# A change to a kernel

A Trainium2 kernel in Tile. Each change is traced through the code before it is run; then its result is given, and at the end why.

## The inputs

From the reference program:

~~~python
D_MODEL = 1024
BATCH = 1
SEQ = 1024
DEPTH = 1
DEC_BATCH = 8
DEC_SEQ = 8
PAST_LEN = 2048
PAGE_SIZE = 128
N_HEADS = 8
Q_LORA = 384
KV_LORA = 256
NOPE_DIM = 128
ROPE_DIM = 64
V_DIM = D_MODEL // N_HEADS
D_CONV = D_MODEL
CONV_W = 3
D_FF = 4 * D_MODEL
Q_BLOCK = 128
ROPE_THETA = 10000.0
EPS = 1e-6
ATTN_SCALE = (NOPE_DIM + ROPE_DIM) ** -0.5
IN_SPLITS = (Q_LORA, Q_LORA + KV_LORA, Q_LORA + KV_LORA + ROPE_DIM,
             Q_LORA + KV_LORA + ROPE_DIM + D_CONV,
             Q_LORA + KV_LORA + ROPE_DIM + 2 * D_CONV,
             Q_LORA + KV_LORA + ROPE_DIM + 3 * D_CONV)
D_IN = Q_LORA + KV_LORA + ROPE_DIM + 3 * D_CONV + 2 * D_MODEL
kernel_name = "hybrid_mla_shortconv_adaln_decoder_step"
_drawn_inputs = setup_inputs
def setup_inputs(seed: int = 0) -> dict:
    key = jax.random.key(seed)
    ks = jax.random.split(key, 24)
    n_pages = PAST_LEN // PAGE_SIZE
    n_used = DEC_BATCH * n_pages
    n_pool = (n_used * 5) // 4
    f32 = jnp.float32
    nrm = lambda k, s, sc: jax.random.normal(k, s, f32) * sc
    page_table = jax.random.permutation(ks[0], n_pool)[:n_used].reshape(DEC_BATCH, n_pages).astype(jnp.int32)
    return {
        "x_prompt": nrm(ks[1], (BATCH, SEQ, D_MODEL), 1.0),
        "x_sample": nrm(ks[2], (DEC_BATCH, DEC_SEQ, D_MODEL), 1.0),
        "cache_ckv": nrm(ks[3], (DEPTH, n_pool, PAGE_SIZE, KV_LORA), 1.0),
        "cache_krope": nrm(ks[4], (DEPTH, n_pool, PAGE_SIZE, ROPE_DIM), 1.0),
        "state_conv": nrm(ks[5], (DEPTH, DEC_BATCH, CONV_W - 1, D_CONV), 0.5),
        "page_table": page_table,
        "c_prompt": nrm(ks[6], (BATCH, D_MODEL), 1.0),
        "c_sample": nrm(ks[7], (DEC_BATCH, D_MODEL), 1.0),
        "w_ada": nrm(ks[8], (DEPTH, D_MODEL, 6 * D_MODEL), 0.5 * D_MODEL ** -0.5),
        "b_ada": nrm(ks[9], (DEPTH, 6 * D_MODEL), 0.02),
        "g_attn": 1.0 + nrm(ks[10], (DEPTH, D_MODEL), 0.02),
        "w_in": nrm(ks[11], (DEPTH, D_MODEL, D_IN), D_MODEL ** -0.5),
        "g_q": 1.0 + nrm(ks[12], (DEPTH, Q_LORA), 0.02),
        "w_q_b": nrm(ks[13], (DEPTH, Q_LORA, N_HEADS * (NOPE_DIM + ROPE_DIM)), Q_LORA ** -0.5),
        "g_kv": 1.0 + nrm(ks[14], (DEPTH, KV_LORA), 0.02),
        "w_kv_b": nrm(ks[15], (DEPTH, KV_LORA, N_HEADS * (NOPE_DIM + V_DIM)), KV_LORA ** -0.5),
        "conv_w": nrm(ks[16], (DEPTH, CONV_W, D_CONV), CONV_W ** -0.5),
        "w_o": nrm(ks[17], (DEPTH, D_MODEL, D_MODEL), D_MODEL ** -0.5),
        "g_mlp": 1.0 + nrm(ks[18], (DEPTH, D_MODEL), 0.02),
        "w_1": nrm(ks[19], (DEPTH, D_MODEL, D_FF), D_MODEL ** -0.5),
        "w_2": nrm(ks[20], (DEPTH, D_FF, D_MODEL), D_FF ** -0.5),
        "g_final": 1.0 + nrm(ks[21], (D_MODEL,), 0.02),
    }
def setup_inputs(seed=0):
    import zlib
    import numpy as np
    out = dict(_drawn_inputs(seed))
    spreads = {}
    factors = {'cache_ckv': 8.0,
     'cache_krope': 8.0,
     'g_q': 8.0,
     'w_q_b': 3.474,
     'g_kv': 2.911,
     'g_mlp': 6.673,
     'g_final': 7.713,
     'state_conv': 2.679}
    for name, (base, spread) in spreads.items():
        noise = np.random.default_rng([zlib.crc32(name.encode()), seed]).standard_normal(out[name].shape)
        drawn = base * np.exp(spread * noise) if base else spread * noise
        out[name] = __import__('jax').numpy.asarray(drawn.astype(out[name].dtype))
    for name, factor in factors.items():
        out[name] = (out[name] * factor).astype(out[name].dtype)
    return out
~~~

## The kernel

This version passes the check below. Parts that the changes do not touch are left out, as marked.

~~~python
from contextlib import ExitStack
import concourse.bass as bass
import concourse.tile as tile
from concourse import mybir
from concourse._compat import with_exitstack
from concourse.masks import make_identity
F32 = mybir.dt.float32
F32R = mybir.dt.float32r
I32 = mybir.dt.int32
AF = mybir.ActivationFunctionType
ALU = mybir.AluOpType
AX = mybir.AxisListType
PSUM = bass.MemoryType.PSUM
DRAM = bass.MemoryType.DRAM
P = 128
D = 1024
KT = D // P
TP = 1024
NSEQ = 8
NTOK = 8
NS = NSEQ * NTOK
T = TP + NS
CH = [(0, 364), (364, 362), (726, 362)]
NH = 8
QL = 384
CL = 256
FF = 4096
NPG = 16
PAST = 2048
NEWK = PAST + NS
EPS = 1e-6
SCALE = (128 + 64) ** -0.5
PG = 2
BK, BV = 3, 3
NB = 12
XL, XS = (0, 1), (2, 3)
RQ, RD = 2.5, 3.8
C_GA, C_GM, C_GF, C_GQ, C_GKV, C_CW, C_BADA = 0, 8, 16, 24, 27, 29, 53
NCV = 101
@with_exitstack
def hybrid_step(ctx, tc, xT, cT, wada, cvec, win, wqbs, wqn, wqr, wuk, wuv, wukT, wo, w1, w2,
                ktab, ntab, state, ptab, ropeT, ropeS, triM, decM,
                yT, ckvT, krT, convT):
    nc = tc.nc
    def pool(**k):
        if k.get("space") != DRAM:
            k["reuse_waits"] = "tile"
        return tc.tile_pool(**k)
    def scope():
        return ctx.enter_context(ExitStack())
    const = ctx.enter_context(pool(name="const", bufs=1))
    dram = ctx.enter_context(pool(name="dram", bufs=1, space=DRAM))
    def bc(ap, n):
        return ap.unsqueeze(len(ap.shape)).broadcast_to(list(ap.shape) + [n])
    def f(ap):
        return ap.bitcast(F32)
    def split(h, l, src, eng=None):
        nc.scalar.copy(h, src)
        (eng or nc.vector).tensor_tensor(l, src, f(h), ALU.subtract)
    def seqs(ap):
        return ap.rearrange("p (b t) -> p b t", t=NTOK)
    cv = const.tile([P, NCV], F32, name="cv")
    cin = const.tile([P, KT, 10], F32, name="cin")
    nc.sync.dma_start(cin, cT)
    nc.scalar.preload_act_table_set("natural_log_exp_and_others")
    ident = const.tile([P, P], F32, name="ident")
    make_identity(nc, ident)
    ones = const.tile([P, P], F32R, name="ones")
    nc.vector.memset(f(ones), 1.0)
    epsq = const.tile([P, 1], F32, name="epsq")
    nc.vector.memset(epsq, EPS)
    mod = const.tile([P, 24, 2, 10], F32, name="mod")
    cl = const.tile([P, KT, 64], F32R, name="cl")
    A1 = const.tile([P, KT, 10], F32, name="A1")
    A2 = const.tile([P, KT, 10], F32, name="A2")
    ga_d = dram.tile([NH, P, T], F32, name="ga_d")
    gbc_d = dram.tile([NH, P, T], F32, name="gbc_d")
    qa_d = dram.tile([P, 3, TP], F32, name="qa_d")
    ckv_d = dram.tile([P, 2, TP], F32, name="ckv_d")
    kr_d = dram.tile([P, TP], F32, name="kr_d")
    mg_d = dram.tile([NH, P, T], F32, name="mg_d")
    def load_w(wp, src, n=1024, eng=None):
        raw = wp.tile([P, 1024], F32, name="raw", tag="raw", bufs=2)
        nc.sync.dma_start(raw[:, :n], src)
        h = wp.tile([P, 1024], F32R, name="wh", tag="wh")
        l = wp.tile([P, 1024], F32R, name="wl", tag="wl")
        split(h[:, :n], l[:, :n], raw[:, :n], eng)
        return h, l
    def ones_sum(ps, ssum, wk, n):
        sh = wk.tile([P, 364], F32R, name="ssh", tag="ssh")
        sl = wk.tile([P, 364], F32R, name="ssl", tag="ssl")
        split(sh[:, :n], sl[:, :n], ssum)
        nc.tensor.matmul(ps[:, :n], ones, sh[:, :n], start=True, stop=False)
        nc.tensor.matmul(ps[:, :n], ones, sl[:, :n], start=False, stop=True)
    def rsqrt(r, ps, wk, n, C):
        y = wk.tile([P, 364], F32, name="rsy", tag="rsy")
        t = wk.tile([P, 364], F32, name="rst", tag="rst")
        nc.scalar.activation(y[:, :n], ps[:, :n], AF.Ln, bias=epsq, scale=1.0 / C)
        nc.scalar.activation(y[:, :n], y[:, :n], AF.Exp, scale=-0.5)
        nc.scalar.activation(t[:, :n], y[:, :n], AF.Square)
        nc.vector.scalar_tensor_tensor(t[:, :n], ps[:, :n], C * EPS, t[:, :n], ALU.add, ALU.mult)
        nc.vector.tensor_scalar(t[:, :n], t[:, :n], -0.5 / C, 1.5, ALU.mult, ALU.add)
        nc.vector.tensor_tensor(r, y[:, :n], t[:, :n], ALU.mult)
    def ada_load(wp, blk, eng=None):
        hs = []
        for q in range(2):
            h, l = load_w(wp, wada[blk, :, q * 1024:(q + 1) * 1024], 1024, eng if q else None)
            hs.append((h.rearrange("p (k n) -> p k n", k=4), l.rearrange("p (k n) -> p k n", k=4)))
        return hs
    def ada_mm(wk, mm, hs):
        ps = mm()
        i = 0
        for q in range(2):
            for k in range(4):
                for w in hs[q]:
                    nc.tensor.matmul(ps[:64, :256], cl[:, q * 4 + k, :], w[:, k, :],
                                     start=(i == 0), stop=(i == 15))
                    i += 1
        lo = wk.tile([10, 256], F32, name="adl", tag="adl", bufs=1)
        md = wk.tile([10, 256], F32, name="adm", tag="adm", bufs=1)
        nc.scalar.copy(lo, ps[32:42, :256])
        nc.vector.tensor_tensor(md, ps[0:10, :256], lo, ALU.add)
        return md
    def ada_fin(mm, blk, md):
        pt = mm()
        for s in range(2):
            nc.tensor.transpose(pt[:, s * 10:s * 10 + 10], md[:, s * P:(s + 1) * P], ident[:10, :10])
        b = cv[:, C_BADA + 2 * blk:C_BADA + 2 * blk + 2]
        nc.vector.tensor_tensor(mod[:, blk], pt[:, :20].rearrange("p (s c) -> p s c", s=2), bc(b, 10), ALU.add)
    def mod_split(uh, ul, x, r, A, B, c0, n, t, wk, pl=False):
        e = min(c0 + n, TP) - c0
        w = t[:, :e]
        nc.vector.scalar_tensor_tensor(w, x[:, :e], A[:, 0:1], r[:, :e], ALU.mult, ALU.mult)
        if pl:
            nc.scalar.activation(w, w, AF.Identity, bias=B[:, 0:1])
            split(uh[:, :e], ul[:, :e], w, nc.gpsimd)
        else:
            nc.scalar.activation(uh[:, :e], w, AF.Identity, bias=B[:, 0:1])
            nc.vector.scalar_tensor_tensor(ul[:, :e], w, B[:, 0:1], f(uh[:, :e]), ALU.add, ALU.subtract)
        if c0 + n > TP:
            s = wk.tile([P, NS], F32, name="mss", tag="mss")
            tt = nc.gpsimd.tensor_tensor
            tt(s, x[:, e:n], r[:, e:n], ALU.mult)
            tt(seqs(s), seqs(s), bc(A[:, 1:9], NTOK), ALU.mult)
            tt(seqs(s), seqs(s), bc(B[:, 1:9], NTOK), ALU.add)
            nc.scalar.copy(uh[:, e:n], s)
            tt(ul[:, e:n], s, f(uh[:, e:n]), ALU.subtract)
    uh, ul = [], []
    def ch_of(t, c0, n):
        return t[c0] if isinstance(t, dict) else t[:, c0:c0 + n]
    def mmk(ps, n, w, c0, k):
        a, b = w[0][:, k * P:(k + 1) * P], w[1][:, k * P:(k + 1) * P]
        h, l = ch_of(uh[k], c0, n), ch_of(ul[k], c0, n)
        nc.tensor.matmul(ps[:, :n], a, h, start=(k == 0), stop=False)
        nc.tensor.matmul(ps[:, :n], a, l, start=False, stop=False)
        nc.tensor.matmul(ps[:, :n], b, h, start=False, stop=(k == KT - 1))
    def mm24(ps, n, w, c0):
        for k in range(KT):
            mmk(ps, n, w, c0, k)
    pb = scope()
    upool = pb.enter_context(pool(name="upool", bufs=1))
    for k in range(KT):
        uh.append(upool.tile([P, T], F32R, name=f"uh{k}"))
        ul.append(upool.tile([P, T], F32R, name=f"ul{k}"))
    psm = pb.enter_context(pool(name="psm", bufs=4, space=PSUM))
    psx = pb.enter_context(pool(name="psx", bufs=1, space=PSUM, side="right"))
    wp = pb.enter_context(pool(name="wp", bufs=3))
    wk = pb.enter_context(pool(name="wk", bufs=2))
    gw = pb.enter_context(pool(name="gw", bufs=1))
    pdc = scope()
    dc = pdc.enter_context(pool(name="dc", bufs=1, side="right"))
    def mm():
        return psm.tile([P, 512], F32, name="mm", tag="mm")
    def aux(tag):
        return psx.tile([P, 512], F32, name=tag, tag=tag)
    turns = {}
    def rot(*tags):
        turns[tags] = turns.get(tags, -1) + 1
        return aux(tags[turns[tags] % len(tags)])
    convs = wk.tile([P, NH, 9, 2], F32, name="convs", bufs=1)
    qs = dc.tile([P, 3, P], F32R, name="qs")
    kch = dc.tile([P, 2, NS], F32R, name="kch")
    kcl = dc.tile([P, 2, NS], F32R, name="kcl")
    krs = dc.tile([P, NS], F32R, name="krs")
    natn_h = dc.tile([P, CL], F32R, name="natn_h")
    natn_l = dc.tile([P, CL], F32R, name="natn_l")
    pa = scope()
    wka = pa.enter_context(pool(name="wka", bufs=1))
    px = scope()
    xp = px.enter_context(pool(name="xp", bufs=1))
    r1 = gw.tile([P, T], F32, name="r1", tag="cg")
    ssum = gw.tile([P, T], F32, name="ssum", tag="bz")
    xk = []
    for k in range(KT):
        x = gw.tile([P, T], F32, name="x7", tag="z") if k == KT - 1 else xp.tile([P, T], F32, name=f"x{k}")
        nc.sync.dma_start(x[:, :CH[0][1]], xT[:, k, :CH[0][1]])
        xk.append(x)
    nc.sync.dma_start(cv, cvec)
    qraw = dc.tile([P, 2, 1024], F32, name="qraw", tag="QLt")
    raws = [qraw[:, 0], qraw[:, 1], dc.tile([P, 1024], F32, name="raw2", tag="QRt"),
            xp.tile([P, 1024], F32, name="raw3")]
    hl0 = dc.tile([P, 1024], F32R, name="wah", tag="OLh"), dc.tile([P, 1024], F32R, name="wal", tag="OLl")
    hls = [hl0, (uh[7], ul[7]), (uh[6], ul[6]), (uh[5], ul[5])]
    hq = {}
    def half(i):
        if i == 11:
            hls[3] = [gw.tile([P, 1024], F32R, name="w11", tag=t) for t in ("vb", "bz")]
        hl = hls[i % 4 if i < 14 else 17 - i if i == 14 else 0]
        h, l = (t[:, :1024] for t in hl)
        hq[-1] = nc.sync.dma_start(raws[i % 4], wada[i // 2, :, (i % 2) * 1024:(i % 2) * 1024 + 1024])
        split(h, l, raws[i % 4], nc.gpsimd if i % 2 else None)
        hq[i] = h.rearrange("p (k n) -> p k n", k=4), l.rearrange("p (k n) -> p k n", k=4)
    def rms_cols(dst, pt, wk, parts, n, C):
        st = list(range(0, n - P, P)) + [n - P]
        nb = len(st)
        for b, c in enumerate(st):
            for i, s in enumerate(parts):
                nc.tensor.matmul(pt[:, b:b + 1], s[:, c:c + P], f(ones)[:, :1], start=(i == 0), stop=(i == len(parts) - 1))
        y = wk.tile([P, 2, 9], F32, name="rcy", tag="rcy")
        r, t = y[:, 0, :nb], y[:, 1, :nb]
        nc.scalar.activation(r, pt[:, :nb], AF.Ln, bias=epsq, scale=1.0 / C)
        nc.scalar.activation(r, r, AF.Exp, scale=-0.5)
        nc.vector.tensor_tensor(t, r, r, ALU.mult)
        nc.vector.scalar_tensor_tensor(t, pt[:, :nb], C * EPS, t, ALU.add, ALU.mult)
        nc.vector.tensor_scalar(t, t, -0.5 / C, 1.5, ALU.mult, ALU.add)
        nc.vector.tensor_tensor(r, r, t, ALU.mult)
        for b, c in enumerate(st):
            e = 0 if b < nb - 1 else st[b - 1] + P - c
            dg = wk.tile([P, P], F32, name="rcd", tag="rcd", bufs=2)
            nc.vector.tensor_scalar(dg, ident, r[:, b:b + 1], None, ALU.mult)
            nc.tensor.matmul(dst(c + e, P - e), f(ones), dg[:, e:], start=True, stop=True)
    sg = gw.tile([P, KT, 10], F32, name="sg", tag="sgx", bufs=2)
    nc.scalar.activation(sg, cin, AF.Exp, scale=-1.0)
    nc.vector.tensor_scalar(sg, sg, 1.0, None, ALU.add)
    nc.vector.reciprocal(sg, sg)
    nc.vector.tensor_tensor(sg, sg, cin, ALU.mult)
# ... lines 237 to 241 left out
    sq = gw.tile([P, T], F32, name="sq", tag="vb")
    def x_stats(ci, pr, pt):
        c0, n = CH[ci]
        a = slice(c0, c0 + n)
        for k in range(KT):
            if k == 0:
                nc.scalar.activation(ssum[:, a], xk[k][:, a], AF.Square)
            else:
                nc.scalar.activation(sq[:, a], xk[k][:, a], AF.Square)
                nc.vector.tensor_tensor(ssum[:, a], ssum[:, a], sq[:, a], ALU.add)
        rms_cols(lambda c, w: pr[:, c:c + w], pt, wka, [ssum[:, a]], n, D)
        nc.scalar.copy(r1[:, a], pr[:, :n])
    def x_mod(ci, k):
        c0, n = CH[ci]
        a = slice(c0, c0 + n)
        x = xk[k][:, a]
        mod_split(uh[k][:, a], ul[k][:, a], x, r1[:, a], A1[:, k], mod[:, k, 1], c0, n, x, wk)
        for w, ps in zip(wq, accs[ci]):
            mmk(ps, n, w, c0, k)
# ... lines 261 to 263 left out
    for k in range(KT):
# ... lines 265 to 269 left out
        if k == KT - 2:
            half(15)
        if k in XL:
            ci = XL.index(k) + 1
            c0, n = CH[ci]
            with tc.issue_after(hq[-1].ins):
# ... lines 276 to 279 left out
        x_mod(0, k)
        if k in XS:
            x_stats(XS.index(k) + 1, aux("S"), aux("tp"))
        while XS[0] <= k and done[1] <= k:
            x_mod(1, done[1])
            done[1] += 1
# ... lines 286 to 291 left out
    rt = xp.tile([P, 2, T], F32, name="rt")
    nc.sync.dma_start(rt, ropeT)
    qa = xp.tile([P, 3, T], F32, name="qa")
    kv = xp.tile([P, 2, T], F32, name="kv")
    rows = {}
    def low_norm(dst, row, n_t, C, gcol):
        for c0, n in CH:
            ps = aux("o")
            ones_sum(ps, row[:, c0:c0 + n], wka, n)
            r = wka.tile([P, 364], F32, name="lr", tag="lr")
            rsqrt(r[:, :n], ps, wka, n, C)
            for j in range(n_t):
                nc.vector.scalar_tensor_tensor(dst[:, j, c0:c0 + n], dst[:, j, c0:c0 + n],
                                               cv[:, gcol + j:gcol + j + 1], r[:, :n], ALU.mult, ALU.mult)
    def low_part(kind, j, c0, n, ps):
        dst = (qa, kv)[kind]
        if (j, c0) == (0, 0):
            rows[kind] = gw.tile([P, T], F32, name="lsum", tag=("bz", "cg")[kind])
        row = rows[kind]
        nc.vector.tensor_copy(dst[:, j, c0:c0 + n], ps[:, :n])
        if j == 0:
            nc.scalar.activation(row[:, c0:c0 + n], ps[:, :n], AF.Square)
        else:
            sq = wka.tile([P, 364], F32, name="lsq", tag="lsq")
            nc.scalar.activation(sq[:, :n], ps[:, :n], AF.Square)
            nc.gpsimd.tensor_tensor(row[:, c0:c0 + n], row[:, c0:c0 + n], sq[:, :n], ALU.add)
    def low_tile(kind, j, w):
        for c0, n in CH:
            ps = mm()
            mm24(ps, n, w, c0)
            low_part(kind, j, c0, n, ps)
# ... lines 323 to 333 left out
    kr = gw.tile([P, T], F32, name="kr", tag="z")
# ... lines 335 to 355 left out
    QLt = dc.tile([P, 2, 4, 2, 2, 64], F32R, name="QLt", tag="QLt")
    QRt = dc.tile([P, 4, 2, 2, 64], F32R, name="QRt", tag="QRt")
    pti = dc.tile([P, NSEQ * NPG], I32, name="pti")
    nc.gpsimd.dma_start(pti, ptab.broadcast_to([P, NSEQ * NPG]))
    pid = dc.tile([P, 1], I32, name="pid")
# ... lines 361 to 363 left out
    dm = dc.tile([P, 4, NS], F32, name="dm")
    nc.sync.dma_start(dm, decM)
    st = wk.tile([P, NH, NSEQ, 2], F32, name="st", bufs=1)
    nc.sync.dma_start(st, state)
    ptn = dc.tile([P, 4, 64], F32R, name="ptn")
    nc.vector.memset(f(ptn), 0.0)
    OLh = dc.tile([P, 2, NH, NSEQ, NTOK], F32R, name="OLh", tag="OLh")
    OLl = dc.tile([P, 2, NH, NSEQ, NTOK], F32R, name="OLl", tag="OLl")
    ms = wk.tile([P, NH, NS], F32, name="ms", bufs=1)
    def score_add(dst, ps, s, n):
        lo = wk.tile([P, 256], F32, name="dlo", tag="qlo")
        a = slice(s * 64, s * 64 + 64)
        b = slice(64 - s * 64, 128 - s * 64)
        nc.scalar.copy(lo[a, :n], ps[b, :n])
        nc.vector.tensor_tensor(dst[a], ps[a, :n], lo[a, :n], ALU.add)
    pq = scope()
    qp = pq.enter_context(pool(name="qp", bufs=1))
    def queries():
        qt = qp.tile([64, 1536], F32, name="qt")
        rs = qp.tile([64, 2, 32], F32, name="rs")
# ... lines 384 to 394 left out
        qd = qp.tile([64, NH, 2, 64], F32, name="qd")
# ... lines 396 to 398 left out
        ta = qp.tile([64, NH, 32], F32, name="ta")
        tb = qp.tile([64, NH, 32], F32, name="tb")
# ... lines 401 to 404 left out
        ta = qp.tile([64, NH, 32], F32, name="ta2")
        tb = qp.tile([64, NH, 32], F32, name="tb2")
# ... lines 407 to 410 left out
        def put(dst, ps):
            src = ps.rearrange("p (h j s t) -> p s j h t", h=NH, s=2, t=NTOK)
            for s in range(2):
                for j in range(4):
                    hd = dst[:, j, s, s].rearrange("p (h t) -> p h t", t=NTOK)
                    ld = dst[:, j, s, 1 - s].rearrange("p (h t) -> p h t", t=NTOK)
                    split(hd, ld, src[:, s, j])
# ... lines 418 to 420 left out
        qnh = qp.tile([P, 512], F32R, name="qnh")
        qnl = qp.tile([P, 512], F32R, name="qnl")
# ... lines 423 to 447 left out
    NG_ = NPG // PG
    def gather(dst, tab, i):
        nc.gpsimd.indirect_dma_start(out=dst, out_offset=None, in_=tab,
                                     in_offset=bass.IndirectOffsetOnAxis(ap=pti[:, i:i + 1], axis=0))
    def load_k(j, s, g):
        raw = ds.tile([P, PG, 384], F32, name="kraw", tag="kraw", bufs=BK)
        for i in range(PG):
            gather(raw[:, i], ktab, (2 * j + s) * NPG + g * PG + i)
        kh = ds.tile([P, PG, 384], F32R, name="kh", tag="kh", bufs=2)
        kl = ds.tile([P, PG, 256], F32R, name="kl", tag="kl", bufs=2)
        nc.scalar.copy(kh, raw)
        nc.vector.tensor_tensor(kl, raw[:, :, :256], f(kh[:, :, :256]), ALU.subtract)
        nc.vector.tensor_tensor(kh[64:, :, 256:], raw[64:, :, 256:], f(kh[64:, :, 256:]), ALU.subtract)
        return kh, kl
    def load_v(j, s, g):
        raw = ds.tile([P, PG, CL], F32, name="nraw", tag="nraw", bufs=BV)
        if s is None:
            nc.sync.dma_start(raw, wuv[j].rearrange("p (c n) -> p c n", c=2))
        else:
            for i in range(PG):
                gather(raw[:, i], ntab, (2 * j + s) * NPG + g * PG + i)
        nh = ds.tile([P, PG, CL], F32R, name="nh", tag="nh", bufs=2)
        nl = ds.tile([P, PG, CL], F32R, name="nl", tag="nl", bufs=2)
        split(nh, nl, raw)
        return nh, nl
    def q_of(j, s):
        a = [QLt[:, c, j, s].rearrange("p a n -> p (a n)") for c in range(2)]
        return a[0], a[1], QRt[:, j, s].rearrange("p a n -> p (a n)")
    def score5(o, q, k0h, k0l, k1h, k1l, kr_):
        nc.tensor.matmul(o, q[0], k0h, start=True, stop=False)
        nc.tensor.matmul(o, q[0], k0l, start=False, stop=False)
        nc.tensor.matmul(o, q[1], k1h, start=False, stop=False)
        nc.tensor.matmul(o, q[1], k1l, start=False, stop=False)
        nc.tensor.matmul(o, q[2], kr_, start=False, stop=True)
    def decode():
# ... lines 483 to 485 left out
        def more_k():
            if klist:
                kq.append(load_k(*klist.pop(0)))
        def more_v():
            if vlist:
                vq.append(load_v(*vlist.pop(0)))
        def p_t(Pp, g):
            pt = rot("tp", "S")
            for i in range(PG):
                k = g * PG + i
                nc.tensor.transpose(pt[:, i * P:(i + 1) * P], Pp[:, k * P:(k + 1) * P], ident)
            PT = ds.tile([P, PG, 4, 64], F32R, name="PT", tag="PT", bufs=2)
            src = pt[:, :PG * P].rearrange("p (g s n) -> p g s n", g=PG, s=2)
            nc.scalar.copy(PT[:, :, 0::3], src)
            nc.vector.tensor_tensor(PT[:, :, 1:3], src, f(PT[:, :, 0::3]), ALU.subtract)
            return PT
        more_k()
        yield
        for j in range(4):
            Pp = ds.tile([P, NEWK], F32, name="Pp", tag="Pp")
# ... lines 506 to 520 left out
            mx = wk.tile([P, 1], F32, name="dmx", tag="dmx")
            nc.vector.reduce_max(mx, Pp, AX.X)
            nc.vector.tensor_scalar(mx, mx, -SCALE, None, ALU.mult)
            sm = wk.tile([P, 1], F32, name="dsm", tag="dsm")
            nc.scalar.activation(Pp, Pp, AF.Exp, bias=mx, scale=SCALE, accum_out=sm)
            rc = wk.tile([P, 1], F32, name="drc", tag="drc")
# ... lines 527 to 540 left out
            for g in range(NG_):
                PT = PTn
# ... lines 543 to 554 left out
            O = ds.tile([P, CL], F32, name="O", tag="O")
# ... lines 556 to 584 left out
    NV = TP + 2 + NSEQ * (NTOK + 2)
    NZ = NV - 2
    def tail(c0, n):
        return min(c0 + n, TP) - c0
    def gate_tile(hd, i, w, sh):
        if i == 0:
            sh["vb"] = gw.tile([P, NV], F32, name="vb", tag="vb")
            sh["z"] = gw.tile([P, NV], F32, name="z", tag="z")
            sh["cg"] = gw.tile([P, T], F32, name="cg", tag="cg")
# ... lines 594 to 598 left out
        if i == 2:
            sh["bz"] = gw.tile([P, T], F32, name="bz", tag="bz")
        bz = sh.get("bz")
        for c0, n in CH:
# ... lines 603 to 615 left out
            else:
                sg = gw.tile([P, 364], F32, name="sgx", tag="sgx", bufs=2)
# ... lines 618 to 632 left out
        def load(it):
            hd, i = it
            return ada_load(wp, 8 + hd) if i is None else load_w(wp, win[6 + 5 * hd + i])
# ... lines 636 to 653 left out
    def merge(main, side, rate):
        owed = 0.0
        for _ in side:
            owed += 1
            while owed >= rate:
                owed -= rate
                next(main, None)
# ... lines 661 to 672 left out
    def load_s(src, n, tag, bufs):
        raw = wpc.tile([P, 512], F32, name="raw", tag="raw", bufs=2)[:, :n]
        nc.sync.dma_start(raw, src)
        h = wpc.tile([P, n], F32R, name="h" + tag, tag="h" + tag, bufs=bufs)
        l = wpc.tile([P, n], F32R, name="l" + tag, tag="l" + tag, bufs=bufs)
        split(h, l, raw, nc.gpsimd)
        return h, l
    def w_pair(hp):
        return load_s(wqr[hp], 384, "wr", 1), load_s(wuv[hp], 512, "wv", 1)
    def w_head(hd):
        return load_s(wqn[hd], 384, "wn", 2), load_s(wuk[hd], 256, "wk", 2)
    w_p, w_h = {}, {}
    def load_t(pl, src, j):
        h = pl.tile([P, TP], F32R, name=f"lh{j}")
        l = pl.tile([P, TP], F32R, name=f"ll{j}")
        for a in (slice(0, 512), slice(512, 1024)):
            raw = wpc.tile([P, 512], F32, name="raw", tag="raw", bufs=2)
            nc.sync.dma_start(raw, src[:, a])
            split(h[:, a], l[:, a], raw)
        return h, l
    rt2 = apc.tile([P, 2, TP], F32, name="rt2")
# ... lines 694 to 709 left out
    gas = gw.tile([P, NH, NS], F32, name="gas", tag="cg")
    gbcs = gw.tile([P, NH, NS], F32, name="gbcs", tag="bz")
# ... lines 712 to 724 left out
    def mmc():
        return psm2.tile([P, 512], F32, name="mm", tag="mm")
    tri = wc.tile([P, P], F32, name="tri", bufs=1)
# ... lines 728 to 732 left out
    HB = 512
    stks, vs, qk = {}, {}, {}
    def proj(ps, w, mh, ml, c0):
        K = len(mh)
        for k in range(K):
            a, b = w[0][:, k * P:(k + 1) * P], w[1][:, k * P:(k + 1) * P]
            nc.tensor.matmul(ps, a, mh[k][:, c0:c0 + HB], start=(k == 0), stop=False)
            nc.tensor.matmul(ps, a, ml[k][:, c0:c0 + HB], start=False, stop=False)
            nc.tensor.matmul(ps, b, mh[k][:, c0:c0 + HB], start=False, stop=(k == K - 1))
    def u_rope(hp, c0):
        if c0 == 0:
            stks[hp] = [wc.tile([P, TP], F32R, name=f"stk{s}", tag=f"stk{s}") for s in range(2)]
        stk = stks[hp]
        ps = mmc() if hp else psS.tile([P, 2, 512], F32, name="S", tag="S")[:, 0]
        proj(ps, w_p[hp][0], qah, qal, c0)
        q = wr.tile([P, HB], F32, name="qro", tag="qro")
# ... lines 749 to 754 left out
    def u_v(hp, kb2):
        vh, vl = vs[hp, kb2] = [wc.tile([P, 2, 256], F32R, name=x_, tag=x_, bufs=6) for x_ in ("vh", "vl")]
# ... lines 757 to 768 left out
    def tpc():
        return psm2.tile([P, 4, P], F32, name="tp", tag="tp")
    def u_qk(hd, which, c0):
        if (which, c0) == (0, 0):
            qk[hd] = [wc.tile([P, TP], F32R, name=x_, tag=x_) for x_ in ("qh", "ql", "kh", "kl")]
        h, l = qk[hd][2 * which:2 * which + 2]
        ps = mmc() if hd or which == 0 else tpc().rearrange("p a n -> p (a n)")
        if which == 0:
            proj(ps, w_h[hd][0], qah, qal, c0)
        else:
            proj(ps, w_h[hd][1], ckh, ckl, c0)
        cs = slice(c0, c0 + HB)
        split(h[:, cs], l[:, cs], ps)
    def units_pair(hp):
        return [lambda c=c: u_rope(hp, c) for c in (0, HB)] + [lambda b=b: u_v(hp, b) for b in range(4)]
    def units_head(hd):
        return [lambda a=a, c=c: u_qk(hd, a, c) for a in (0, 1) for c in (0, HB)]
    def s_tile(hd, i):
# ... lines 787 to 792 left out
        S = psS.tile([P, 2, 512], F32, name="S", tag="S")
# ... lines 794 to 804 left out
        mx = wc.tile([P, 1], F32, name="mx", tag="mx", bufs=3)
        nc.vector.reduce_max(mx, sv, AX.XY)
        nc.vector.tensor_scalar(mx, mx, -SCALE, None, ALU.mult)
        Pt = wc.tile([P, TP], F32, name="Pt", tag="Pt", bufs=3)
        sm = wc.tile([P, 1], F32, name="sm", tag="sm", bufs=3)
        nc.scalar.activation(Pt[:, :n].rearrange("p (e w) -> p e w", e=ne), sv, AF.Exp,
                             bias=mx, scale=SCALE, accum_out=sm)
        rc = wc.tile([P, 1], F32, name="rc", tag="rc", bufs=3)
# ... lines 813 to 815 left out
    def t_tile(i, Pt, PT):
        u = i % 2
        for b0 in range(0, i + 1, 4):
            nb = min(4, i + 1 - b0)
            if b0 // 4 >= len(PT):
                PT.append([wc.tile([P, 4, 256], F32R, name=x_, tag=x_, bufs=3) for x_ in ("PTh", "PTl")])
            h, l = PT[b0 // 4]
            tp = tpc()
            for b in range(nb):
                nc.tensor.transpose(tp[:, b], Pt[:, (b0 + b) * P:(b0 + b + 1) * P], ident)
            dst = slice(u * P, (u + 1) * P)
            split(h[:, :nb, dst], l[:, :nb, dst], tp[:, :nb])
    def av(hd, m, PT):
        cs = slice(m * 256, (m + 1) * 256)
        ga = wc.tile([P, 256], F32, name="ga", tag="ga")
        gb = wc.tile([P, 256], F32, name="gb", tag="gb", bufs=1)
# ... lines 832 to 843 left out
        mg = wc.tile([P, 256], F32, name="mg", tag="mg", bufs=1)
# ... lines 845 to 855 left out
    def u_tiles(k, pl, c0, n):
        return [pl.tile([P, n], F32R, name=f"u{x_}{k}_{c0}", tag=f"u{x_}{k}_{c0}", bufs=1) for x_ in "hl"]
    def residual(k, ps, gsel, c0, n):
        g = mod[:, 16 + k, gsel]
        e = tail(c0, n)
        x = x1[k][c0]
        nc.vector.scalar_tensor_tensor(x[:, :e], ps[:, :e], g[:, 0:1], x[:, :e], ALU.mult, ALU.add)
        if e < n:
            t = wk.tile([P, NS], F32, name="rs_", tag="rs_", bufs=2)
            nc.vector.tensor_tensor(seqs(t), seqs(ps[:, e:n]), bc(g[:, 1:9], NTOK), ALU.mult)
            nc.gpsimd.tensor_tensor(x[:, e:], x[:, e:], t, ALU.add)
    def w_next(hp, un=None):
        if un:
            un()
        w_p[hp] = w_pair(hp)
# ... lines 871 to 873 left out
    NT_ = NH * 8
    for t in range(NT_):
        hd, i = divmod(t, 8)
        if i == 0:
# ... lines 878 to 889 left out
            else:
# ... lines 891 to 901 left out
                def f_ada(b):
# ... lines 903 to 908 left out
                    for k in range(KT):
                        if k % 4 == b % 4 and k < KT - 1:
                            raw = wkd.tile([P, n0], F32, name="mraw", tag="mraw", bufs=2)
                            nc.sync.dma_start(raw, mg_d[k, :, :n0])
                            split(uh[k][0], ul[k][0], raw)
                        if k % 4 == b % 4:
                            x1[k][0] = w0.tile([P, n0], F32, name=f"x1_{k}_0")
# ... lines 916 to 919 left out
                def f_wo(o):
                    if fins:
                        fins.pop(0)()
                    wos.append(load_w(wpd, wo[(o + 2) % KT]))
                    ps = mmc()
                    mm24(ps, n0, wos[o], 0)
                    residual(o, ps, 0, 0, n0)
# ... lines 927 to 935 left out
        if i % 2 == 1:
            pend = (hd, i // 2, PT)
            PT = []
# ... lines 939 to 951 left out
    def mm():
        return psm.tile([P, 512], F32, name="mm", tag="mm")
    for k in range(KT):
        raw = mr.tile([P, T - cr], F32, name="mrest", tag="mrest")
# ... lines 956 to 959 left out
    for k in range(KT):
        for c0, n in CH[1:]:
            x1[k][c0] = x1p.tile([P, n], F32, name=f"x1_{k}_{c0}")
            nc.sync.dma_start(x1[k][c0], xT[:, k, c0:c0 + n])
    ssum = {c0: x1p.tile([P, n], F32, name=f"ssum_{c0}") for c0, n in CH}
    def sq_acc(k, c0, n, eng):
        a = ssum[c0]
        if k == 0:
            nc.scalar.activation(a, x1[k][c0], AF.Square)
        else:
            sq = wk.tile([P, 364], F32, name="sq2", tag="sq2", bufs=2)
            nc.scalar.activation(sq[:, :n], x1[k][c0], AF.Square)
            eng.tensor_tensor(a, a, sq[:, :n], ALU.add)
# ... lines 973 to 975 left out
    def wo_tile(o, w, c0, n):
        ps = mm()
        mm24(ps, n, w, c0)
        residual(o, ps, 0, c0, n)
        sq_acc(o, c0, n, nc.gpsimd if o < KT - 1 else nc.vector)
# ... lines 981 to 988 left out
    def stats(c0, n):
        ps = mm()
        ones_sum(ps, ssum[c0], wk, n)
        r = wk.tile([P, 364], F32, name="r2", tag="r3", bufs=2)
        rsqrt(r[:, :n], ps, wk, n, D)
        return r
    def norm2(r, c0, n):
        for k in range(KT):
            t = wk.tile([P, 364], F32, name="u2", tag="u2", bufs=2)
            h, l = u2[k][0][c0], u2[k][1][c0] = u_tiles(k, upool if c0 else w0, c0, n)
            mod_split(h, l, x1[k][c0], r, A2[:, k], mod[:, 8 + k, 1], c0, n, t, wk, k % 2 == 1)
# ... lines 1000 to 1010 left out
    G = 2
    NG = FF // P // G
    def up_part(w, hh, hl_, c0, n):
        ps = mm()
        mm24(ps, n, w, c0)
        t = wh_.tile([P, 364], F32, name="hd", tag="hd")
        nc.scalar.activation(t[:, :n], ps[:, :n], AF.Relu)
        nc.gpsimd.tensor_tensor(t[:, :n], t[:, :n], t[:, :n], ALU.mult)
        split(hh[:, c0:c0 + n], hl_[:, c0:c0 + n], t[:, :n])
    def down_mm(ps, o, ws, hs, c0, n):
        for j, (w, h) in enumerate(zip(ws, hs)):
            a, b = (t[:, o * P:(o + 1) * P] for t in w)
            hh, hl_ = h
            nc.tensor.matmul(ps[:, :n], a, hh[:, c0:c0 + n], start=(j == 0), stop=False)
            nc.tensor.matmul(ps[:, :n], a, hl_[:, c0:c0 + n], start=False, stop=False)
            nc.tensor.matmul(ps[:, :n], b, hh[:, c0:c0 + n], start=False, stop=(j == len(ws) - 1))
    def down(ws, hs):
        for c0, n in CH:
            for o in range(KT):
                ps = mm()
                down_mm(ps, o, ws, hs, c0, n)
                residual(o, ps, 1, c0, n)
    def f_stats(last, c0, n):
        ps = mm()
        sh = wk.tile([P, 364], F32R, name="ssh", tag="ssh")
        sl = wk.tile([P, 364], F32R, name="ssl", tag="ssl")
        split(sh[:, :n], sl[:, :n], ssum[c0])
        nc.tensor.matmul(ps[:, :n], ones, sh[:, :n], start=True, stop=False)
        nc.tensor.matmul(ps[:, :n], ones, sl[:, :n], start=False, stop=False)
        for i, s in enumerate(last):
            nc.tensor.matmul(ps[:, :n], f(ones), s, start=False, stop=(i == 1))
        r = wk.tile([P, 364], F32, name="r3", tag="r3", bufs=2)
        rsqrt(r[:, :n], ps, wk, n, D)
        return r
    def f_out(r, c0, n):
        for k in range(KT):
            o = x1[k][c0]
            if k % 3 == 1:
                nc.gpsimd.tensor_tensor(o, o, r[:, :n], ALU.mult)
            else:
                nc.vector.scalar_tensor_tensor(o, o, cv[:, C_GF + k:C_GF + k + 1], r[:, :n], ALU.mult, ALU.mult)
            nc.sync.dma_start(yT[:, k, c0:c0 + n], o)
    def down_last(ws, hs):
        late = None
        for c0, n in CH[::-1]:
            for o in range(KT):
# ... lines 1057 to 1060 left out
                sq = ssum[c0] if o == 0 else wk.tile([P, 364], F32, name="sq2", tag="sq2", bufs=2)[:, :n]
# ... lines 1062 to 1074 left out
    def load_i(it):
        if it[0] == "u":
            return load_w(wp, w1[it[1] * G + it[2]])
        return [load_w(wp, w2[it[1] * G + j]) for j in range(it[2])]
    def h_tiles():
        return [wh_.tile([P, T], F32R, name=x_, tag=x_, bufs=2 * G) for x_ in ("hh", "hl")]
# ... lines 1081 to 1104 left out
def rope(nc, wk, dst, ps, rt, n):
    sw = wk.tile([P, 512], F32, name="rsw", tag="rsw", bufs=1)
    nc.vector.tensor_tensor(dst, ps[:, :n], rt[:, 0], ALU.mult)
    for b in range(4):
        o = b ^ 1
        nc.vector.tensor_tensor(sw[o * 32:o * 32 + 32, :n], ps[b * 32:b * 32 + 32, :n],
                                rt[b * 32:b * 32 + 32, 1], ALU.mult)
    nc.gpsimd.tensor_tensor(dst, dst, sw[:, :n], ALU.add)
def _layout(i):
    import numpy as np
    def tiles(w, n):
        K, N = w.shape
        return w.reshape(K // P, P, N // n, n).transpose(2, 1, 0, 3).reshape(N // n, P, -1)
    def vec(v):
        return v.reshape(-1, P).T
# ... lines 1120 to 1161 left out
    pos = np.concatenate([np.arange(TP), np.tile(PAST + np.arange(NTOK), NSEQ)]).astype(f32)
    ang = (inv[:, None] * pos[None]).astype(np.float64)
    cs, sn = np.cos(ang).astype(f32), np.sin(ang).astype(f32)
    a["ropeT"] = np.stack([np.tile(cs, (4, 1)), np.concatenate([sn, -sn, sn, -sn], 0)], 1)
# ... lines 1166 to 1178 left out
_INS = ['x_prompt', 'x_sample', 'cache_ckv', 'cache_krope', 'state_conv', 'page_table', 'c_prompt', 'c_sample',
        'w_ada', 'b_ada', 'g_attn', 'w_in', 'g_q', 'w_q_b', 'g_kv', 'w_kv_b', 'conv_w', 'w_o', 'g_mlp', 'w_1', 'w_2',
        'g_final']
_ORDER = ["xT", "cT", "wada", "cvec", "win", "wqbs", "wqn", "wqr", "wuk", "wuv", "wukT", "wo", "w1", "w2",
          "ktab", "ntab", "state", "ptab", "ropeT", "ropeS", "triM", "decM"]
_OUTS = [("yT", (P, KT, T)), ("ckvT", (P, 2, T)), ("krT", (64, T)), ("convT", (P, NH, 9, 2))]
def kernel(**inputs):
# ... lines 1186 to 1191 left out
    for name in _ORDER:
        arr = lay[name]
        arrays[f"in_{name}"] = arr
        args.append(nc.dram_tensor(f"in_{name}", arr.shape, mybir.dt.from_np(arr.dtype), kind="ExternalInput").ap())
    for name, shape in _OUTS:
        args.append(nc.dram_tensor(f"out_{name}", shape, F32, kind="ExternalOutput").ap())
# ... lines 1198 to 1210 left out
~~~

## The check

Each version is built for the chip and then run in the instruction-level simulator with its race detector on. The run must end, and the outputs must be finite and agree with the reference within bounds. A version can fail by a data race, a semaphore race, a deadlock, NaN or inf, wrong values, a read of memory that it has not written, or a refusal by the build. The simulator fills memory that was never written with NaN and refuses most reads of bytes that still belong to an earlier tile. Tile gives a tile its slot at its first write; tiles of one tag take their slots in the order in which the code first writes them, while other ready work may be reordered; a deadlock over slots is found when the kernel is built.

## Change 1, to the kernel above

~~~diff
--- before.py
+++ after.py
@@ -33,7 +33,7 @@
 PG = 2
 BK, BV = 3, 3
 NB = 12
-XL, XS = (0, 1), (2, 3)
+XL, XS = (0, 2), (1, 3)
 RQ, RD = 2.5, 3.8
 C_GA, C_GM, C_GF, C_GQ, C_GKV, C_CW, C_BADA = 0, 8, 16, 24, 27, 29, 53
 NCV = 101
~~~

### Trace

1. The diff has one hunk. `XL, XS` changes from `(0, 1), (2, 3)` to `(0, 2), (1, 3)`. In the printed lines these tuples set the trip of the `for k in range(KT)` loop that loads x chunk 1 or 2, the trip that runs `x_stats` with `aux("S")` and `aux("tp")`, and the start of `x_mod(1, ...)`. Buffers touched are `xk`, `ssum`, `sq`, `r1`, `uh`, `ul`, and `accs[1]`. Shapes and tags do not change.

2. The first trips by hand. At k=0, `XL.index(0) + 1` is 1, so chunk 1 (columns 364 to 725) is loaded under `tc.issue_after(hq[-1].ins)`; then comes `x_mod(0, 0)`. At k=1 no load occurs; `x_mod(0, 1)` runs, then `x_stats(1, ...)`, then the while loop with `XS[0] = 1`. At k=2 `XL.index(2) + 1` is 2, so chunk 2 (columns 726 to 1087) is loaded. At k=3 `XS.index(3) + 1` is 2, giving `x_stats(2, ...)`.

3. Is any x column read before its load? Chunk 1 is traced at k=0 and read at k=1; chunk 2 is traced at k=2 and read at k=3. The load body is partly left out (lines 276 to 279), but `ci` reaches it as 1 and then 2, the same set as before. Both loads precede their statistics in trace order, so the dependence is a tracked write followed by a read.

4. Does an in-place write spoil statistics? `x_mod` passes `x` as both source and `t`, and `w = t[:, :e]` is overwritten. The statistics for chunk 1 read all eight `xk[k][:, a]` at k=1, before `while XS[0] <= k and done[1] <= k` starts. Chunk 2 columns are disjoint from those `x_mod(1, ...)` overwrites. The values of x entering both statistics are still the raw ones.

5. The modulation operands need checking. At k=1 the while loop runs `x_mod(1, 0)` and `x_mod(1, 1)`, if `done[1]` starts at 0 (its definition is left out). Each reads `A1[:, k]` and `mod[:, k, 1]`. The calls `x_mod(0, 0)` and `x_mod(0, 1)` have already read the same columns, so their writers are earlier in trace order. A middle trip, k=4, runs only `x_mod(1, 4)` after `x_mod(0, 4)`. The last, k=7, runs `x_mod(1, 7)`. Each accumulator still gets k from 0 to 7 in order, with `start=(k == 0)` and `stop=(k == KT - 1)`.

6. PSUM slots: `psm` has four banks and `psx` holds one bank per tag. Could `x_stats` on `S` or `tp` now wait for an accumulator opened earlier? `accs[1]` opens at k=1 and closes at k=7. Before the change it opened at k=2 and `x_stats(2, ...)` came at k=3, so a live `accs[1]` already coexisted with `S` and `tp` at k=3. `x_stats(1, ...)` itself precedes the opening. The new interval is only the rest of k=1 and the trip k=2 up to its while loop; transients there are in left-out lines 265 to 269 and 276 to 279. The same transients for later blocks must run from k=3 with `accs[1]` live, which bounds what they can take. The allocation of `accs` is not printed.

7. SBUF reuse: `half(11)` takes tags `vb` and `bz` from `sq` and `ssum`. Their last user is `x_stats(2, ...)`, still at k=3, because `XS[1]` is unchanged. `half(1)` to `half(3)` stage in `uh[7]`, `uh[6]`, `uh[5]` and the `ul` tiles of the same index; of the `uh` and `ul` tiles the earlier `x_mod(1, 0)` and `x_mod(1, 1)` write only those of index 0 and 1, columns 364 to 725. No staging bytes are met.

8. Is a cycle possible through `issue_after`? At k=2 the chunk 2 load follows a later `hq[-1]`. That DMA waits for `raws[i % 4]`, freed by an earlier `split`, which may wait for matmuls on an earlier half. None of these consumes x chunk 2 or its statistics, which are traced later. The chain points backward only.

9. Chunk 2's modulation lies partly in lines 286 to 291, left out; `XS[1]` is still 3, so nothing printed moves there.

10. Weighing: the change moves a load one trip later and statistics one trip earlier, keeping load, statistics, modulation in order for both chunks. The riskiest new access is the read of chunk 1 at k=1, closed by `ci = XL.index(k) + 1` giving 1 at k=0. The residual doubt is the unseen bank allocation. The forecast is a pass.

Verdict before the run: it passes the check (chance of passing: 88 in 100).

### Result

The version passed the check.

## Why change 1 passed

A near version read memory that it had not written, or went out of bounds:

~~~text
RuntimeError: Attempt to read data for sbuf tensor r1_133 (id: 38) accessed memory that's uninitialized
~~~

From that version to this one:

~~~diff
--- before.py
+++ after.py
@@ -34,5 +34,5 @@
 BK, BV = 3, 3
 NB = 12
-XL, XS = (1, 2), (3, 3)
+XL, XS = (0, 2), (1, 3)
 RQ, RD = 2.5, 3.8
 C_GA, C_GM, C_GF, C_GQ, C_GKV, C_CW, C_BADA = 0, 8, 16, 24, 27, 29, 53
~~~

The place most likely to break is the pairing of trips to chunks. `ci = XL.index(k) + 1` and `x_stats(XS.index(k) + 1, aux("S"), aux("tp"))` both use `index`, which returns only the first match. With `XL, XS = (0, 2), (1, 3)` the entries of each tuple differ: chunks 1 and 2 are loaded at k=0 and k=2, and their statistics run at k=1 and k=3. Each chunk is therefore loaded before `x_stats` reads it, and `nc.scalar.copy(r1[:, a], pr[:, :n])` fills both column ranges of `r1`.

The near version had `XS` as (3, 3). At k=3 `XS.index(3) + 1` is 1, and no trip gives 2, so `x_stats(2, ...)` never runs and `r1` columns 726 to 1087 are never written. The message names `r1_133` as uninitialized, which fits. The reader is likely `x_mod(2, k)` in left-out lines, through `r1[:, a]`. That version's `XL` of (1, 2) still loaded both chunks before k=3. The rule that decides is in the code: `index` on a tuple with a repeated value never reaches the second entry. That an unwritten read fails is shown by the message.

On a chip. No chip run of this version is shown, and a pass in the simulator leaves that open.

The trace in hindsight. The forecast was right. Step 2 decided it: it gave `x_stats(1, ...)` at k=1 and computed `XS.index(3) + 1` as 2, so each chunk gets its statistics, and steps 3 to 5 kept load, statistics and modulation in order. The trace did not name the repeated entry as the risk; step 10 chose the chunk 1 read at k=1, while the near run failed on `r1`. Steps 3, 5, 6, 8 and 9 rested partly on left-out lines, and step 6 inferred what the transients may take without seeing `accs` allocated. The pass settles the doubts of steps 6 and 8: the build found no deadlock over PSUM slots or through `issue_after`.

To carry over. When a change edits a tuple of trip numbers read through `index(k)`, evaluate the lookup for every trip and confirm that each chunk is produced exactly once, after its load and before its first reader. A repeated trip number silently drops the later chunk.
